# A change to a kernel

A Trainium2 kernel in Tile. Each change is traced through the code before it is run; then its result is given, and at the end why.

## The inputs

From the reference program:

~~~python
D_MODEL = 1024
BATCH = 1
SEQ = 512
DEPTH = 1
MLA_HEADS = 8
MLA_Q_LORA = 256
MLA_KV_LORA = 128
MLA_NOPE = 64
MLA_ROPE = 32
MLA_V = 64
MLA_QK = MLA_NOPE + MLA_ROPE
MLA_WIDTH = MLA_HEADS * MLA_V
ROPE_THETA = 10000.0
FOX_HEADS = 8
FOX_HEAD_DIM = 64
FOX_WIDTH = FOX_HEADS * FOX_HEAD_DIM
Q_BLOCK = 128
IN_SPLIT_SIZES = (MLA_Q_LORA, MLA_KV_LORA, MLA_ROPE, FOX_WIDTH, FOX_WIDTH, FOX_WIDTH, FOX_HEADS, D_MODEL, D_MODEL)
IN_COLS = MLA_Q_LORA + MLA_KV_LORA + MLA_ROPE + 3 * FOX_WIDTH + FOX_HEADS + 2 * D_MODEL
N_EXPERTS = 64
N_GROUPS = 8
TOPK_GROUPS = 4
TOP_K = 6
D_EXPERT = 256
D_SHARED = 256
ROUTED_SCALE = 2.5
EXPERT_BLOCK = 128
N_MOD = 6
NORM_EPS = 1e-6
NEG_INF = -1e30
HEAD_DIM = 64
H_NSA = 4
H_DIL = 6
H_SB = 6
DIL_PAIRS = ((128, 1), (512, 4), (2048, 16))
N_DIL_GROUPS = len(DIL_PAIRS)
H_PER_DIL = H_DIL // N_DIL_GROUPS
CMP_LEN = 32
CMP_STRIDE = 16
CMP_HIDDEN = 128
SEL_BLOCK = 64
SEL_TOPK = 16
WIN_NSA = 512
D_FF = 4 * D_MODEL
RMS_EPS = 1e-6
def setup_inputs(seed=0):
    out = dict(first_inputs(seed))
    for name, value in second_inputs(seed + 1).items():
        if name != "x":
            out[name + "_2"] = value
    return out
def setup_inputs(seed=0):
    import zlib
    import numpy as np
    out = dict(_drawn_inputs(seed))
    spreads = {}
    factors = {'g_mix_norm': 3.141,
     'g_q_lat': 8.0,
     'g_kv_lat': 6.682,
     'norm_mix_2': 4.624,
     'norm_mlp_2': 3.387,
     'qk_gain_nsa_2': 8.0,
     'qk_gain_dil_2': 8.0,
     'cmp_pe_2': 2.871}
    for name, (base, spread) in spreads.items():
        noise = np.random.default_rng([zlib.crc32(name.encode()), seed]).standard_normal(out[name].shape)
        drawn = base * np.exp(spread * noise) if base else spread * noise
        out[name] = jnp.asarray(drawn.astype(out[name].dtype))
    for name, factor in factors.items():
        out[name] = (out[name] * factor).astype(out[name].dtype)
    return out
~~~

## The kernel

This version passes the check below. Parts that the changes do not touch are left out, as marked.

~~~python
import math
from contextlib import ExitStack
from itertools import chain, islice
import numpy as np
import concourse.bass as bass
import concourse.tile as tile
from concourse import mybir
from concourse.bass import ds
from concourse._compat import with_exitstack
F32 = mybir.dt.float32
F32R = mybir.dt.float32r
BF = mybir.dt.bfloat16
# ... lines 13 to 17 left out
T, D, NCH = 512, 1024, 4
KC = D // 128
NEG = -1e30
EPS = 1e-6
def const_table():
# ... lines 23 to 39 left out
    for g, (w, r) in enumerate(((128, 1), (512, 4), (2048, 16))):
# ... lines 41 to 47 left out
class Kern:
    def __init__(self, ctx, tc, I, out):
        self.ctx, self.tc, self.nc, self.I, self.out = ctx, tc, tc.nc, I, out
        self.keep = ctx.enter_context(tc.tile_pool(name="keep", bufs=1))
# ... lines 52 to 62 left out
    def acc(self, name="acc"):
        return self.ps.tile([128, 512], F32, name=name, tag="acc", bufs=4)
    def sps(self, name="s"):
        return self.ps.tile([128, 512], F32, name=name, tag="s", bufs=2)
    def tps(self, name="t"):
        return self.ps.tile([128, 512], F32, name=name, tag="t", bufs=2)
    def split(self, src, hi, lo):
        self.nc.scalar.activation(hi, src, AF.Copy)
# ... lines 71 to 84 left out
    def split_w(self, r, after=None, k0=None):
# ... lines 86 to 96 left out
    def split_gain(self, src, hi, lo, k0):
        for k in range(src.shape[1]):
            g = self.gcol[:, k0 + k:k0 + k + 1]
            self.nc.scalar.activation(hi[:, k], src[:, k], AF.Copy, scale=g)
# ... lines 101 to 127 left out
    def consts(self, between=()):
        between = iter(between)
        nc, keep, I = self.nc, self.keep, self.I
        self.cst = keep.tile([128, 8], F32, name="cst")
        nc.sync.dma_start(self.cst, I["cst"][:, :8])
        with self.tc.tile_pool(name="cs", bufs=1) as tp:
            jp = tp.tile([128, 128], I32, name="jp")
            nc.gpsimd.iota(jp, pattern=[[1, 128]], base=0, channel_multiplier=-1)
            self.ident = keep.tile([128, 128], F32, name="ident")
            nc.vector.tensor_scalar(self.ident, jp[:, :128], 0.0, None, op0=OP.is_equal)
            self.identb = keep.tile([128, 128], BF, name="identb")
            nc.vector.tensor_copy(self.identb, self.ident)
            self.cmask = keep.tile([128, 128], BF, name="cmask")
            nc.vector.tensor_scalar(self.cmask, jp[:, :128], 0.0, NEG, op0=OP.is_gt, op1=OP.mult)
            self.before = keep.tile([128, 128], BF, name="before")
            nc.vector.tensor_scalar(self.before, jp[:, :128], 0.0, None, op0=OP.is_gt)
            self.onesb = keep.tile([128, 128], BF, name="onesb")
            nc.vector.memset(self.onesb, 1.0)
            self.ones = keep.tile([128, 128], F32, name="ones")
            nc.vector.memset(self.ones, 1.0)
        self.eps = keep.tile([128, 1], F32, name="eps")
        nc.vector.memset(self.eps, EPS)
        rows = self.keep.tile([96, 128], F32, name="rows")
        nc.vector.memset(rows, 0.0)
        self.col0 = {}
        at = 0
        for name in ("c", "g_mix_norm", "g_q_lat", "g_kv_lat", "norm_mix_2", "norm_mlp_2"):
            a = I[name].rearrange("o (r p) -> (o r) p", p=128)
            nc.sync.dma_start(rows[at:at + a.shape[0], :], a)
            self.col0[name] = at
            at += a.shape[0]
            next(between, None)
        for _ in between:
            pass
        pc = self.tps()
        nc.tensor.transpose(pc[:, :96], rows, self.ident[:96, :96])
        self.cols = keep.tile([128, 96], F32, name="cols")
        nc.vector.tensor_copy(self.cols, pc[:, :96])
        self.cond = keep.tile([128, 8], F32, name="cond")
        self.act_last = nc.scalar.activation(self.cond, self.cols[:, :8], AF.Silu)
    def col(self, name, j):
        return self.cols[:, self.col0[name] + j:self.col0[name] + j + 1]
    def mod_load(self, half, k2):
        r = self.raw(2048).rearrange("p (k g n) -> p k g n", k=2, g=2)
        w = self.I["w_mod"][0].rearrange("(k p) n -> p k n", p=128)
        for g in range(2):
            c0 = g * D + half * 512
            self.nc.sync.dma_start(r[:, :, g, :], w[:, 2 * k2:2 * k2 + 2, c0:c0 + 512])
            yield r
    def mod_first(self, pool, half, p):
        nc, I = self.nc, self.I
        if half == 0:
            self.condb = pool.tile([128, KC, 32], F32, name="condb")
            self.nc.scalar.activation(self.condb, self.cond[:, :, None].to_broadcast([128, KC, 32]), AF.Copy)
        for g in range(2):
            nc.tensor.matmul(p[32 * g:32 * g + 32], self.ones[0:1, 0:32], self.brow[:, 2 * g + half, :], start=True, stop=False)
        for k2 in range(4):
            r = self.modr.pop(0) if self.modr else list(self.mod_load(half, k2))[0]
            for u in range(2):
                k = 2 * k2 + u
                for g in range(2):
                    self.mod_last = nc.tensor.matmul(p[32 * g:32 * g + 32], self.condb[:, k, :], r[:, u, g, :],
                                                     start=False, stop=(k == KC - 1))
            yield
        sm = pool.tile([64, 512], F32, name="msm", tag="w2k", bufs=4)
        nc.vector.tensor_copy(sm, p[:64])
        t = self.tps()
        for j in range(4):
            nc.tensor.transpose(t[:, j * 64:(j + 1) * 64], sm[:, j * 128:(j + 1) * 128], self.ident[:64, :64])
        mc = pool.tile([128, 2, 4], F32, name="mc", bufs=2)
        nc.vector.tensor_copy(mc, t[:, :256].rearrange("p (j g r) -> p g j r", j=4, g=2)[:, :, :, 0])
        yield mc
    def mod_steps(self, j, acc):
        nc, I = self.nc, self.I
        w = I["w_mod"][0]
        def step(q):
            if q == 0:
                nc.gpsimd.memset(acc, 0.0)
                nc.sync.dma_start(acc[0:1, :], I["b_mod"][:, j * D:(j + 1) * D])
            r = self.load_w(w, j * D, D, 2 * q, 2)
            for u in range(2):
                k = 2 * q + u
# ... lines 210 to 220 stand in the diff
        v = self.nc.vector
        v.tensor_scalar(y.bitcast(I32), ms.bitcast(I32), -0.5, 1597463007.0, op0=OP.mult, op1=OP.add)
        v.tensor_scalar(ms, ms, -0.5, None, op0=OP.mult)
        for _ in range(3):
            v.tensor_tensor(t, y, y, op=OP.mult)
            v.tensor_tensor(t, t, ms, op=OP.mult)
            v.scalar_tensor_tensor(y, t, 1.5, y, op0=OP.add, op1=OP.mult)
    def rstd(self, srcs, st, scr, width=D, after=None):
        nc, n = self.nc, len(srcs)
        for j, src in enumerate(srcs):
            d = nc.scalar.activation(scr(j), src, AF.Square, accum_out=st[:, j:j + 1])
            if after is not None:
                self.order(after, d)
        ms = st[:, 0:n]
        nc.vector.tensor_scalar(ms, ms, 1.0 / width, EPS, op0=OP.mult, op1=OP.add)
        self.rsqrt(st[:, 2 * n:3 * n], ms, st[:, n:2 * n])
        return [st[:, 2 * n + j:2 * n + j + 1] for j in range(n)]
    def softmax_p(self, wk, s_ps, n):
        nc = self.nc
        st = wk.tile([128, 4], F32, name="st", tag="st", bufs=12)
        nc.vector.tensor_reduce(st[:, 1:2], s_ps[:, :n], axis=AX.X, op=OP.max, negate=True)
        P = wk.tile([128, 512], F32, name="P", tag="P", bufs=4)
        nc.scalar.activation(P[:, :n], s_ps[:, :n], AF.Exp, bias=st[:, 1:2], accum_out=st[:, 2:3])
        nc.vector.reciprocal(st[:, 3:4], st[:, 2:3])
        return P, st
    def to_pt(self, P, PT, i):
        nc = self.nc
        t = self.tps()
        for kb in range(i + 1):
            nc.tensor.transpose(t[:, kb * 128:(kb + 1) * 128], P[:, kb * 128:(kb + 1) * 128], self.ident)
        dst = PT[:, :i + 1, i * 128:(i + 1) * 128]
        src = t[:, :(i + 1) * 128].rearrange("p (k q) -> p k q", q=128)
        nc.scalar.activation(dst, src, AF.Copy)
    @staticmethod
    def run(g):
        for _ in g:
            pass
    @staticmethod
    def mix(g, *fs):
        f = chain(*fs)
        for _ in g:
            next(f, None)
        Kern.run(f)
    def causal_pair(self, wk, qs, ks, vs, o):
        nc = self.nc
        PTs = []
        for hs in range(2):
            PT = wk.tile([128, 4, 512], F32, name="PT", tag="PT", bufs=2)
            PTs.append(PT)
            for i in range(NCH):
                n = (i + 1) * 128
                s = self.sps()
                nc.tensor.matmul(s[:, :n], qs[hs][:, i * 128:n], ks[hs][:, :n], start=True, stop=False)
                nc.tensor.matmul(s[:, i * 128:n], self.identb, self.cmask, start=False, stop=True)
                P, st = self.softmax_p(wk, s, n)
                nc.vector.tensor_scalar(P[:, :n], P[:, :n], st[:, 3:4], None, op0=OP.mult)
                self.to_pt(P, PT, i)
                yield
        po = self.acc("po")
        for kb in range(NCH):
            for hs in range(2):
                nc.tensor.matmul(po[hs * 64:(hs + 1) * 64, kb * 128:], vs[hs](kb), PTs[hs][:, kb, kb * 128:],
                                 start=(kb == 0), stop=(kb == NCH - 1))
        self.split(po, o.hi, o.lo)
    def rope_pos(self, pool):
        self.pos = pool.tile([128, 512], I32, name="ri", tag="w2k", bufs=4)
        self.rowcast(self.pos, self.I["positions"])
    def rope_tables(self, pool):
        nc, pi = self.nc, self.pos
        tab = pool.tile([128, 4, 512], F32, name="rope", tag="o2")
        ang = tab[:, 0, :]
        nc.vector.tensor_copy(ang, pi)
        nc.vector.tensor_scalar(ang, ang, self.cst[:, 0:1], None, op0=OP.mult)
        outs = []
        magic = 12582912.0
        c1 = 6.28125
        rest = 2 * math.pi - c1
        c2 = float(np.float32(np.round(rest * 2 ** 20) / 2 ** 20))
        c3 = float(np.float32(rest - c2))
        for name, off in (("cos", 0.25), ("sin", 0.0)):
# ... lines 301 to 305 left out
            nc.vector.scalar_tensor_tensor(r, kk, -c1, ang, op0=OP.mult, op1=OP.add)
# ... lines 307 to 316 left out
    def phase_a(self, ffn):
# ... lines 318 to 321 left out
        hp = right.enter_context(tc.tile_pool(name="ah", bufs=1, side="right"))
# ... lines 323 to 332 left out
        def early():
            for k2 in range(2):
                for g, r in enumerate(self.mod_load(0, k2)):
# ... lines 336 to 362 left out
        st = ap.tile([128, 12], F32, name="xst")
# ... lines 364 to 368 left out
        def h_cols(half, p):
# ... lines 370 to 374 left out
            for j in range(4):
                k = 4 * half + j
                t = self.tps()
# ... lines 378 to 381 left out
                if j % 2:
                    nc.scalar.activation(f, t, AF.Identity, scale=scc[:, j:j + 1], bias=mc[:, 0, j:j + 1])
# ... lines 384 to 411 left out
        def fox_qk(g, parts=(0, 1), bank=self.acc, rows=None):
            for tl, base, row in [((fqt, 416, 64), (fkt, 928, 65))[j] for j in parts]:
                wb = self.stream(w, base + g * 256, 256)
                for j in range(2):
# ... lines 416 to 421 left out
                    nc.scalar.activation(t[0:64, 0, :], p[0:64], AF.Copy, scale=sc)
                    nc.scalar.activation(t[0:64, 1, :], p[64:128], AF.Copy, scale=sc)
# ... lines 424 to 442 left out
        nc.vector.tensor_scalar(ls[:, 0:4], ls[:, 0:4], 1.0 / 256, EPS, op0=OP.mult, op1=OP.add)
        nc.vector.tensor_scalar(ls[:, 4:8], ls[:, 4:8], 1.0 / 128, EPS, op0=OP.mult, op1=OP.add)
# ... lines 445 to 448 left out
        for c in range(NCH):
            nc.vector.tensor_scalar(lat[:, c, 0:256], ps[c][:, 0:256], ls[:, 16 + c:17 + c], None, op0=OP.mult)
            nc.scalar.activation(lat[:, c, 256:384], ps[c][:, 256:384], AF.Copy, scale=ls[:, 20 + c:21 + c])
            nc.scalar.activation(lat[:, c, 384:416], ps[c][:, 384:416], AF.Copy)
            nc.vector.tensor_tensor(lf[:, c, :], ps[c][:, 416:424], bf, op=OP.add)
        for j, (o, jo, gn, gj) in enumerate(((qlat, 0, "g_q_lat", 0), (qlat, 1, "g_q_lat", 1), (kvlat, 0, "g_kv_lat", 0))):
            t = self.tps()
# ... lines 456 to 460 left out
        t = self.tps()
# ... lines 462 to 471 left out
        pk = self.tps()
# ... lines 473 to 475 left out
        nc.scalar.activation(kpe[64:96], pk[64:96], AF.Copy)
# ... lines 477 to 479 left out
        def forget():
# ... lines 481 to 485 left out
            nc.scalar.activation(e, e, AF.Exp, scale=-1.0)
            nc.scalar.activation(e, e, AF.Ln, bias=1.0)
            nc.vector.scalar_tensor_tensor(z, lf, 0.0, e, op0=OP.min, op1=OP.subtract)
            pF = self.tps()
# ... lines 490 to 493 left out
            nc.scalar.activation(Fp, pF[:8], AF.Copy)
            nc.scalar.activation(Fn, pF[:8], AF.Copy, scale=-1.0)
# ... lines 496 to 517 left out
        for pr in range(4):
# ... lines 519 to 527 left out
            for u in range(2):
# ... lines 529 to 535 left out
                nc.scalar.activation(qt[0:64, u, :], p[0:64], AF.Copy, scale=msc)
# ... lines 537 to 543 left out
            self.act_last = nc.scalar.activation(kt[0:64, 0, :], p[0:64], AF.Copy)
            nc.vector.tensor_copy(kt[0:64, 1, :], p[64:128])
            if pr == 0:
                nc.scalar.activation(kt[64:96, 0, :], kpe[64:96], AF.Copy)
                nc.scalar.activation(kt[64:96, 1, :], kpe[64:96], AF.Copy)
            else:
                nc.gpsimd.tensor_copy(kt[64:96], kpe[64:96, None, :].to_broadcast([32, 2, 512]))
            if pr % 2:
                v_t.append(unit("vm").rearrange("p a (b n) -> p (a b) n", n=256))
                for c in range(NCH):
# ... lines 554 to 557 left out
                    nc.scalar.activation(v_t[g][:, c, :], p[:, :256], AF.Copy)
# ... lines 559 to 573 left out
        def fox_v(g):
# ... lines 575 to 577 left out
            for c in range(NCH):
# ... lines 579 to 585 left out
                nc.scalar.activation(fv[:, c, :], p[:, :256], AF.Copy)
# ... lines 587 to 589 left out
        def gates(b):
# ... lines 591 to 593 left out
            for j in range(2):
                p = self.acc()
                yield from self.proj_parts(p, wb, slice(j * 128, (j + 1) * 128), hT)
                nc.scalar.activation(t[:, j, :], p, AF.Tanh, scale=0.5)
# ... lines 598 to 619 left out
        for b in range(4):
            wa = self.stream(I["w_o_mla"][0], b * 256, 256, nk=4)
            wf = self.stream(I["w_o_fox"][0], b * 256, 256, nk=4)
            for j in range(2):
# ... lines 624 to 633 left out
                nc.scalar.activation(mg.hi[:, m, :], f, AF.Copy, scale=0.5)
# ... lines 635 to 640 left out
        xr = self.xres
        with tc.tile_pool(name="wo", bufs=1, side="right") as wo:
# ... lines 643 to 648 left out
            for half in range(2):
                ps = [self.acc() if half == 0 or j > 1 else self.sps() for j in range(4)]
                for kk in range(KC):
                    if half == 0 and kk == 4:
                        self.rowcast(mgate, self.modd[0:1, :])
                    if kk == 4:
                        for i in (2 * half, 2 * half + 1):
                            nc.sync.dma_start(xr[:, i, :], I["x"][0, i * 128:(i + 1) * 128, :])
# ... lines 657 to 672 left out
                for c in range(2):
                    for n in range(2):
# ... lines 675 to 677 left out
                        x = xr[:, 2 * half + c, s]
# ... lines 679 to 710 left out
    def parts(self, p):
        a, out = 0, []
        for j, n in enumerate(self.kind(p)[0]):
# ... lines 714 to 719 left out
    def open_head(self):
# ... lines 721 to 724 left out
        hp = self.hp = self.hd.enter_context(self.tc.tile_pool(name="bh", bufs=1))
# ... lines 726 to 734 left out
    def head_loads(self, which=None):
        for j, (t, name) in enumerate(((self.wro, "w_router"), (self.wsg, "w_sh_gate"), (self.wsu, "w_sh_up"))):
            if which in (None, 0) and j == 0 or which in (None, 1) and j == 1 or which in (None, 3) and j == 2:
                self.nc.sync.dma_start(t.rearrange("p (h k) n -> p h k n", h=2), self.I[name][0].rearrange("(h p k) n -> p h k n", h=2, k=4))
    def ffn_norm(self, half):
        nc, hp, hT = self.nc, self.hp, self.h2T
        xr = [self.xres[:, 2 * half + c, :] for c in range(2)]
        np_ = self.np
        st = np_.tile([128, 6], F32, name="st2", bufs=2)
        scr = np_.tile([128, D], F32, name="scr2")
        rs = self.rstd(xr, st, lambda j: scr)
        for c in range(2):
            i = 2 * half + c
            h2 = np_.tile([128, D], F32, name="h2", bufs=2)
            nc.vector.scalar_tensor_tensor(h2, xr[c], rs[c], self.af, op0=OP.mult, op1=OP.mult)
            nc.vector.tensor_tensor(h2, h2, self.shf, op=OP.add)
            nc.sync.dma_start(self.h2d[i * 128:(i + 1) * 128, :], h2)
            for h in range(2):
                t = self.tps()
# ... lines 754 to 760 left out
                else:
                    nc.scalar.activation(hT[sl], t4, AF.Copy)
    BIG = 1e30
    def route_setup(self):
# ... lines 765 to 787 left out
        for n, share, ranks in self.KINDS:
            for j, a in enumerate(ranks or ()):
                if a is not None:
                    nc.gpsimd.tensor_copy(self.ranks[:, j, p:p + n], self.i64[:64, a:a + n])
            for j, a in enumerate(share):
# ... lines 793 to 851 left out
    def load_gu(self, r, sel, e, h):
        r = r.rearrange("p (u k n) -> p u k n", u=2, k=4)
        for u, name in enumerate(("w_exp_gate", "w_exp_up")):
# ... lines 855 to 883 left out
    def gather(self, xg, tok):
        return self.nc.gpsimd.indirect_dma_start(
            out=xg, out_offset=None, in_=self.h2d, in_offset=bass.IndirectOffsetOnAxis(ap=tok, axis=0),
            bounds_check=T - 1, oob_is_err=False)
    def slots_T(self, xg):
        nc, ep = self.nc, self.ep
        xT = ep.tile([128, KC, 128], F32, name="xT", bufs=2)
        for h in range(2):
            t = self.tps()
            for k in range(4):
                self.pe(nc.tensor.transpose(t[:, k * 128:(k + 1) * 128], xg.rearrange("q (h p k) -> q h k p", h=2, k=4)[:, h, k, :], self.ident))
# ... lines 895 to 897 left out
            else:
                nc.scalar.activation(xT[:, :4], t4, AF.Copy)
        return xT
    def expert_h(self, parts, xT, gate, name="hs"):
# ... lines 902 to 906 left out
        hs = ep.tile([128, 256], F32, name=name, bufs=2 if name == "hs" else 1)
        self.act_last = nc.scalar.activation(hs, pg[:, :256], AF.Silu)
        nc.vector.scalar_tensor_tensor(hs, hs, gate, pg[:, 256:], op0=OP.mult, op1=OP.mult)
        return hs
    def hidden_T(self, hs):
        nc, ep = self.nc, self.ep
        t = self.sps("ht")
        for j in range(2):
            self.pe(nc.tensor.transpose(t[:, j * 128:(j + 1) * 128], hs[:, j * 128:(j + 1) * 128], self.ident))
        hT = ep.tile([128, 2, 128], F32, name="hT")
        nc.scalar.activation(hT, t[:, :256].rearrange("p (j n) -> p j n", j=2), AF.Copy)
# ... lines 918 to 935 left out
    def combine(self, done, cs=range(NCH)):
        nc, xr = self.nc, self.xres
        for c in cs:
            for h in range(2):
                p = self.acc()
                s = slice(h * 512, (h + 1) * 512)
                for i, (S, y) in enumerate(done):
# ... lines 943 to 945 left out
                nc.vector.tensor_tensor(xr[:, c, s], xr[:, c, s], p, op=OP.add)
# ... lines 947 to 952 left out
    def phase_b(self):
        nc, tc, I = self.nc, self.tc, self.I
        xr, hT, hp = self.xres, self.h2T, self.hp
# ... lines 956 to 961 left out
        def load_fixed(p):
            es = self.FIXED[p]
            loads[p] = {j: [None] * 4 for j in range(len(es))}
            for h in range(2):
                for j, e in enumerate(es):
# ... lines 967 to 1005 left out
        for j in range(3):
            t = rt.tile([128, D], F32, name=f"xg{j}")
# ... lines 1008 to 1013 left out
        pp = self.tps()
# ... lines 1015 to 1025 left out
        def payload(pay, gate, scr):
            shp = list(gate.shape)
            ones = self.ones[:, None, :shp[2]].to_broadcast(shp)
            nc.scalar.activation(pay[..., 0], ipf[:, :, None].to_broadcast(shp), AF.Copy)
            for c in range(NCH):
                nc.scalar.activation(pay[:, c, :, 1], ones[:, c], AF.Copy, scale=float(c))
            nc.scalar.activation(pay[..., 2], ones, AF.Copy)
# ... lines 1033 to 1045 left out
        for j, src in enumerate((key, cnr)):
# ... lines 1047 to 1052 left out
        for p, es in enumerate(self.FIXED):
            for i, e in enumerate(es):
# ... lines 1055 to 1070 left out
        for p, es in enumerate(self.FIXED):
# ... lines 1072 to 1076 left out
        for name, src in (("pos", pos), ("gate", sco)):
            t = self.tps()
# ... lines 1079 to 1081 left out
            nc.scalar.activation(sT, t[:64], AF.Copy)
            t = self.tps()
# ... lines 1084 to 1086 left out
            nc.scalar.activation(o, t[:, :NCH * n2].rearrange("p (c b) -> p c b", c=NCH), AF.Copy)
# ... lines 1088 to 1091 left out
        nc.tensor.matmul(po[:n2, 1:2], lim2[0:1], self.ones[0:1, 0:1], start=True, stop=True)
# ... lines 1093 to 1105 left out
        nc.tensor.matmul(po[0:1, n2:n2 + 1], self.ones[:n2, 0:1], Po[:, n2:], start=True, stop=True)
# ... lines 1107 to 1121 left out
        self.ep = ep = ex.enter_context(tc.tile_pool(name="be", bufs=1))
# ... lines 1123 to 1134 left out
        for i, p in enumerate(ks[2] + ks[3] + ks[5]):
# ... lines 1136 to 1150 left out
        for i, p in enumerate(seq):
# ... lines 1152 to 1167 left out
        for n, (at, *r) in enumerate(stream):
# ... lines 1169 to 1187 left out
        down_at = {i: [c] for c, i in enumerate([i for i, p in enumerate(seq) if len(self.experts(p)) == 3][:NCH])}
# ... lines 1189 to 1196 left out
        def overflow():
# ... lines 1198 to 1200 left out
            with tc.If(more > 0):
                with tc.For_i(0, more) as q:
# ... lines 1203 to 1212 left out
                    with tc.For_i(0, nb) as _:
# ... lines 1214 to 1217 left out
                        xg = xo[:, :D]
                        nc.gpsimd.memset(xg, 0.0)
                        self.gather(xg, o1)
                        xT = self.slots_T(xg)
# ... lines 1222 to 1224 left out
                        hs = self.expert_h(parts, xT, o3, "ho")
                        self.combine([(self.pick(o2), self.expert_out(parts, self.hidden_T(hs)))])
# ... lines 1227 to 1232 left out
        for i, p in enumerate(seq):
# ... lines 1234 to 1238 left out
            (parts, hs), nxt = nxt, None
# ... lines 1240 to 1261 left out
            hT = self.hidden_T(hs)
# ... lines 1263 to 1265 left out
            for c in down_at.get(i, []):
                for n in range(2):
                    pd = self.acc()
                    s = slice(n * 512, (n + 1) * 512)
                    for k in range(2):
                        self.pe(nc.tensor.matmul(pd, hsT[:, k, c * 128:(c + 1) * 128], wd[:, k, s], start=(k == 0), stop=(k == 1)))
                    nc.vector.tensor_tensor(xr[:, c, s], xr[:, c, s], pd, op=OP.add)
            done.append((self.pick(tokf[:, p:p + 1]), self.expert_out(parts, hT, y)))
            for g in infos:
                self.run(g)
            issue(2 * i + 1)
        self.chain = None
        assert not stream
        g = self.hold.tile([128, self.RAW], F32, name="rawh", bufs=self.NP)
        self.gains = g[:, :D], g[:, D:]
        self.rowcast(self.gains[0], I["g_final"].rearrange("(o d) -> o d", o=1))
        self.rowcast(self.gains[1], I["norm_mix_2"])
        self.done, self.ex = done, ex
        bwx.close()
    def dve(self, d):
        if self.dchain:
            self.order(self.dchain[-1], d)
        self.dchain = [d]
        return d
    def act(self, d):
        if self.achain:
            self.order(self.achain[-1], d)
        self.achain = [d]
        return d
    def tail(self):
        nc, xr, hT = self.nc, self.xres, self.cT
        v, mm, pe, dve, act, ac = nc.vector, nc.tensor.matmul, self.pe, self.dve, self.act, nc.scalar.activation
        done, banks = self.done, {}
        self.banks = banks
        gfin, gmix = self.gains
        tlx = ExitStack()
        tl = tlx.enter_context(self.tc.tile_pool(name="tl", bufs=1, side="right"))
        st = tl.tile([128, 6, NCH], F32, name="nst")
        eps2 = tl.tile([128, 1], F32, name="eps2")
        nc.gpsimd.memset(eps2, EPS * EPS)
        xa = self.hold.tile([128, self.RAW], F32, name="rawh", bufs=self.NP)
        xb = tl.tile([128, 2 * D], F32, name="xb")
        xg = [t[:, j * D:(j + 1) * D] for t in (xa, xb) for j in range(2)]
        N = 396
        w = self.I["w_in_2"][0]
        raws = [self.load_w(w, 256, N, 4 * h, 4) for h in range(2)]
        self.kvp, wbs, lows, turned_ = [], [], [], {}
        self.chain, self.dchain, self.achain = [], [], [self.pin]
        for q in range(4):
            if q < 3:
                hi, lo = self.hilo(2 * N)
            else:
                r = self.raw(2048).bitcast(F32R)
                hi, lo = r[:, :2 * N], r[:, D:D + 2 * N]
            hi, lo = [t.rearrange("p (k n) -> p k n", n=N) for t in (hi, lo)]
            src = raws[q // 2][:, 2 * (q % 2):2 * (q % 2) + 2]
            nc.scalar.activation(hi, src, AF.Copy)
            lows.append((lo, src, hi))
            wbs.append(Split(hi, lo))
        def low(q):
            lo, src, hi = lows[q]
            dve(v.tensor_tensor(lo, src, hi.bitcast(F32), op=OP.subtract))
        def summed(c, h, i):
            self.partial(c, h, *done[i], i, self.acc if 0 < c < 3 else self.sps)
        def add(c, h):
            s = slice(h * 512, (h + 1) * 512)
            dve(v.tensor_tensor(xr[:, c, s], xr[:, c, s], banks.pop((c, h)), op=OP.add))
        def square(c):
            sq = tl.tile([128, D], F32, name="sq", bufs=1)
            act(ac(sq, xr[:, c, :], AF.Square, accum_out=st[:, 0, c:c + 1]))
        def scaled(c):
            dve(v.tensor_tensor(xg[c], xr[:, c, :], gfin, op=OP.mult))
        def square_g(c):
            sq = tl.tile([128, D], F32, name="sq", bufs=1)
            act(ac(sq, xg[c], AF.Square, accum_out=st[:, 1, c:c + 1]))
        def root(c, a, b, bias):
            l = tl.tile([128, NCH], F32, name="ln", bufs=2)
            n = c.stop - c.start
            act(ac(l[:, :n], st[:, a, c], AF.Ln, bias=bias, scale=1.0 / D))
            act(ac(st[:, b, c], l[:, :n], AF.Exp, scale=-0.5))
        def newton(c, a, b, add):
            t = st[:, 5, c]
            dve(v.tensor_scalar(st[:, a, c], st[:, a, c], -0.5 / D, -0.5 * add, op0=OP.mult, op1=OP.add))
# ... lines 1349 to 1358 stand in the diff
            dve(v.scalar_tensor_tensor(xn, xg[c], st[:, 3, c:c + 1], gmix, op0=OP.mult, op1=OP.mult))
            turned_[c] = xn
        def turned(c):
            ts = banks[c] = []
            for h in range(2):
                t = self.tps()
                for k in range(4):
                    kk = 4 * h + k
                    pe(nc.tensor.transpose(t[:, k * 128:(k + 1) * 128], turned_[c][:, kk * 128:(kk + 1) * 128], self.ident))
                ts.append(t.rearrange("p (k n) -> p k n", k=4))
        def part(c, h):
            return slice(None), slice(4 * h, 4 * h + 4), slice(c * 128, (c + 1) * 128)
        def high(c):
            for h in range(2):
                act(ac(hT.hi[part(c, h)], banks[c][h], AF.Copy))
        def rest(c):
            for h in range(2):
                dve(v.tensor_tensor(hT.lo[part(c, h)], banks[c][h], hT.hi[part(c, h)].bitcast(F32), op=OP.subtract))
        def products(c, low):
            cc = slice(c * 128, (c + 1) * 128)
            if not low:
                self.kvp.append(self.acc()[:, :N])
            p = self.kvp[c]
            for kk in range(KC):
                wb, k = wbs[kk // 2], kk % 2
                if low:
                    pe(mm(p, hT.hi[:, kk, cc], wb.lo[:, k], start=False, stop=(kk == KC - 1)))
# ... lines 1386 to 1396 stand in the diff
        low(0)
        add(0, 0)
        add(1, 0)
        low(1)
        add(0, 1)
        square(0)
# ... lines 1403 to 1408 stand in the diff
        scaled(1)
        square(1)
        turned(0)
        for h in range(2):
            for i in range(2):
                summed(3, h, i)
        high(0)
        square_g(1)
# ... lines 1417 to 1458 stand in the diff
        self.early.close()
    def turn_chunk(self, i, hT):
        nc = self.nc
        x = self.xres[:, i, :]
        for h in range(2):
            t = self.tps()
            for k in range(4):
                kk = 4 * h + k
                nc.tensor.transpose(t[:, k * 128:(k + 1) * 128], x[:, kk * 128:(kk + 1) * 128], self.ident)
            sl = (slice(None), slice(4 * h, 4 * h + 4), slice(i * 128, (i + 1) * 128))
            self.split(t.rearrange("p (k n) -> p k n", k=4), hT.hi[sl], hT.lo[sl])
    def qk_norm(self, pool, p, gcol, dst):
        nc = self.nc
        n = p.shape[-1]
        sq = pool.tile([128, 512], F32, name="qsq", tag="w2k", bufs=3)[:, :n]
        nc.scalar.activation(sq, p, AF.Square)
        tot = self.tps()
        nc.tensor.matmul(tot[:, :n], self.bd, sq, start=True, stop=True)
        r = pool.tile([128, 512], F32, name="qr", tag="w2k", bufs=3)[:, :n]
        nc.scalar.activation(r, tot[:, :n], AF.Ln, bias=self.eps, scale=1.0 / 64)
        nc.scalar.activation(r, r, AF.Exp, scale=-0.5)
        t = pool.tile([128, 512], F32, name="qt", tag="w2k", bufs=3)[:, :n]
        nc.vector.tensor_tensor(t, r, r, op=OP.mult)
        nc.scalar.activation(sq, tot[:, :n], AF.Identity, bias=self.eps, scale=1.0 / 64)
        nc.vector.scalar_tensor_tensor(t, sq, -0.5, t, op0=OP.mult, op1=OP.mult)
        nc.vector.scalar_tensor_tensor(r, t, 1.5, r, op0=OP.add, op1=OP.mult)
        for u in range(2):
            if dst[u] is None:
                continue
            s = slice(u * 64, (u + 1) * 64)
            nc.vector.scalar_tensor_tensor(dst[u], p[s], gcol[u][s], r[s], op0=OP.mult, op1=OP.mult)
    def open_c(self):
        nc, tc = self.nc, self.tc
        self.crx = ExitStack()
        self.rp, self.nraw = self.crx.enter_context(tc.tile_pool(name="cr", bufs=1, side="right")), 3
        self.chp = self.crx.enter_context(tc.tile_pool(name="chp", bufs=1, side="right"))
        hp = self.chp
        self.cT = Split(hp.tile([128, KC, T], F32R, name="c_hh", tag="hh"), hp.tile([128, KC, T], F32R, name="c_hl", tag="hl"))
        self.pin = nc.scalar.preload_act_table_set("natural_log_exp_and_others")
        self.order(self.act_last, self.pin)
    def phase_c(self):
        nc, tc, I = self.nc, self.tc, self.I
        ar = slice(0, None)
        xr, hp, hT = self.xres, self.chp, self.cT
        cx = ExitStack()
        cat = cx.enter_context(tc.tile_pool(name="cat", bufs=1, side="right")).tile([128, 6, T], F32, name="cat")
        w = I["w_in_2"][0]
        att = ExitStack()
        ap = att.enter_context(tc.tile_pool(name="ca", bufs=1))
        cst = I["cst"][:, 8:8 + 22 * 512].rearrange("p (a n) -> p a n", a=22)
        def w2k(name, dt=F32):
            return ap.tile([128, 512], dt, name=name, tag="w2k", bufs=3)
        def unit(name):
            return ap.tile([128, 2, 512], F32, name=name, tag="u4", bufs=6)
        bd = self.bd = ap.tile([128, 128], F32, name="bd")
        nc.vector.memset(bd, 0.0)
        nc.vector.memset(bd[0:64, 0:64], 1.0)
        nc.vector.memset(bd[64:128, 64:128], 1.0)
        g = ap.tile([128, 6], F32, name="gains")
        for u in range(2):
            nc.sync.dma_start(g[u * 64:(u + 1) * 64, 0:4], I["qk_gain_nsa_2"][0].rearrange("n d -> d n"))
            nc.sync.dma_start(g[u * 64:(u + 1) * 64, 4:6], I["qk_gain_dil_2"][0].rearrange("n d -> d n"))
        gq = ap.tile([128, 2], F32, name="gq")
        nc.vector.tensor_scalar(gq[:, 0:1], g[:, 0:1], 0.125, None, op0=OP.mult)
        nc.vector.tensor_scalar(gq[:, 1:2], g[:, 4:5], 0.125, None, op0=OP.mult)
        gk = ap.tile([128, 1], F32, name="gk")
        nc.vector.tensor_copy(gk[0:64], g[0:64, 2:3])
        nc.vector.tensor_copy(gk[64:128], g[64:128, 3:4])
        mk = []
        for j in range(3):
            f = w2k("mkf")
            nc.sync.dma_start(f, cst[:, 13 + j, :])
            m = ap.tile([128, 512], BF, name=f"mk{j}")
            nc.vector.tensor_copy(m, f)
            mk.append(m)
        cm = ap.tile([128, 4, 31], F32, name="cm")
        nc.sync.dma_start(cm, I["cst"][:, 8 + 22 * 512:].rearrange("p (c n) -> p c n", c=4))
        cmb = ap.tile([128, 124], BF, name="cmb")
        nc.vector.tensor_scalar(cmb, cm.rearrange("p c n -> p (c n)"), -1.0, -NEG, op0=OP.add, op1=OP.mult)
        smask = ap.tile([128, 128], BF, name="smask")
# ... lines 1539 to 1542 left out
        nc.vector.tensor_scalar(nones, self.ones, -1.0, None, op0=OP.mult)
# ... lines 1544 to 1556 left out
        def nsa_kv():
# ... lines 1558 to 1562 left out
            for c in range(NCH):
                nc.scalar.activation(kvc[:, c], ps[c][:, 0:128], AF.Copy)
                p4 = ps[c][:, 128:384].rearrange("p (s v d) -> p v s d", s=2, v=2)
                nc.vector.tensor_copy(ksw[:, c].rearrange("p (s d) -> p s d", s=2), p4[:, 0])
                nc.scalar.activation(kvt[:, c, 0:128].rearrange("p (s d) -> p s d", s=2), p4[:, 1], AF.Copy)
                nc.vector.tensor_scalar(gt[:, c, :], ps[c][:, 384:396], -80.0, None, op0=OP.max)
            nc.scalar.activation(gt, gt, AF.Exp, scale=-1.0)
# ... lines 1570 to 1574 left out
            t = self.tps()
# ... lines 1576 to 1579 left out
        def nsa_cmp(kvc):
# ... lines 1581 to 1590 left out
            t = self.tps()
# ... lines 1592 to 1594 left out
            t = self.tps()
# ... lines 1596 to 1621 left out
            nc.scalar.activation(tg, tg, AF.Exp, scale=-2.0 * math.sqrt(2.0 / math.pi))
# ... lines 1623 to 1625 left out
            t = self.tps()
# ... lines 1627 to 1667 left out
        def sb_fin(j, p):
            t = sb[j] = ap.tile([128, 512], F32, name=f"sqk{j}")
            nc.scalar.activation(t, p, AF.Copy, scale=0.125 if j < 3 else 1.0)
        def v_proj(c0, name):
# ... lines 1672 to 1681 left out
            for c in range(NCH):
                nc.scalar.activation(vt[:, c, :], ps[c][:, :384], AF.Copy)
            return vt
        def nsa_pair(pr, qt, ks, kvt, gt, kc, vc):
# ... lines 1686 to 1711 left out
            for u in range(2):
                t = self.tps()
# ... lines 1714 to 1738 left out
            nc.scalar.activation(cat[:, pr, :], po, AF.Copy)
        def dil_all(vt):
            po = self.acc("po")
            for i in range(NCH):
# ... lines 1743 to 1761 left out
                for st in sts:
                    nc.vector.tensor_reduce(st[:, 6:7], st[:, 0:3], axis=AX.X, op=OP.min)
                    nc.scalar.activation(st[:, 7:10], st[:, 0:3], AF.Exp, scale=-1.0, bias=st[:, 6:7])
# ... lines 1765 to 1768 left out
                for gr in range(3):
                    PTs = []
                    for u, st in enumerate(sts):
# ... lines 1772 to 1774 left out
                        t = self.tps()
# ... lines 1776 to 1779 left out
                        nc.scalar.activation(PT[:, :m // 128], src, AF.Copy)
# ... lines 1781 to 1787 left out
            nc.scalar.activation(cat[:, 2, :], po, AF.Copy)
        def sb_scores(pr):
# ... lines 1790 to 1792 left out
            for u in range(2):
                A, B, C = self.sps("sbA"), self.tps("sbB"), self.acc("sbC")
                ats.append([(A, 0), (B, 0), (C, 0), (B, 384)])
            blocks = ((1, True), (3, False), (2, True), (0, True))
            for kb, start in blocks:
                for u, at in enumerate(ats):
# ... lines 1799 to 1808 left out
        def sb_fail(at):
# ... lines 1810 to 1812 left out
            for kb, n in ((1, 512), (2, 256), (0, 512)):
# ... lines 1814 to 1816 left out
                nc.scalar.activation(e, e, AF.Exp, scale=-1.0)
# ... lines 1818 to 1824 left out
        def sb_sums(u, at, sp):
            mm = nc.tensor.matmul
            a = {}
            for kb, n in ((2, 256), (1, 512), (0, 512)):
# ... lines 1829 to 1835 left out
                for j, x in enumerate((sp[kb].hi, sp[kb].lo)):
# ... lines 1837 to 1840 left out
        def sb_pairs(prs, vt):
            ats = sb_scores(prs[0])
            yield
            for pr, nxt in zip(prs, prs[1:] + [None]):
# ... lines 1845 to 1855 left out
                nc.scalar.activation(cat[:, 3 + pr, :], po, AF.Copy)
# ... lines 1857 to 1890 left out
        def out_half(pool, name, act, nkk, half, fin, k0=0):
# ... lines 1892 to 1902 left out
            for c in range(2):
                i = 2 * half + c
                for n in range(2):
                    s = slice(n * 512, (n + 1) * 512)
                    nc.vector.tensor_tensor(xr[:, i, s], xr[:, i, s], ps[2 * c + n], op=OP.add)
# ... lines 1908 to 1915 left out
        def norm(i):
            self.turn_chunk(i, mT)
            ms, r2 = mst[:, 0, i:i + 1], mst[:, 1, i:i + 1]
            nc.scalar.activation(np_.tile([128, D], F32, name="sq", bufs=1), xr[:, i, :], AF.Square, accum_out=ms)
            nc.vector.tensor_scalar(ms, ms, 1.0 / D, EPS, op0=OP.mult, op1=OP.add)
# ... lines 1921 to 1937 left out
        for half in range(2):
# ... lines 1939 to 1954 left out
            for n in range(2):
# ... lines 1956 to 1965 left out
                for c in range(NCH):
                    nc.vector.scalar_tensor_tensor(xr[:, c, s], ps[c], mst[:, 1, c:c + 1], xr[:, c, s], op0=OP.mult, op1=OP.add)
                    if half:
                        nc.sync.dma_start(self.out[0, c * 128:(c + 1) * 128, s], xr[:, c, s])
# ... lines 1970 to 2028 left out
~~~

## The check

Each version is built for the chip and then run in the instruction-level simulator with its race detector on. The run must end, and the outputs must be finite and agree with the reference within bounds. A version can fail by a data race, a semaphore race, a deadlock, NaN or inf, wrong values, a read of memory that it has not written, or a refusal by the build. The simulator fills memory that was never written with NaN and refuses most reads of bytes that still belong to an earlier tile. Tile gives a tile its slot at its first write; tiles of one tag take their slots in the order in which the code first writes them, while other ready work may be reordered; a deadlock over slots is found when the kernel is built.

## Change 1, to the kernel above

~~~diff
--- before.py
+++ after.py
@@ -210,11 +210,12 @@
                 nc.vector.scalar_tensor_tensor(acc, r[:, u, :], self.cond[:, k:k + 1], acc,
                                                op0=OP.mult, op1=OP.add)
             if q == 3:
-                for n in range(2):
-                    p = self.tps()
-                    s = slice(n * 512, (n + 1) * 512)
-                    nc.tensor.matmul(p[0:1], self.ones[:, 0:1], acc[:, s], start=True, stop=True)
-                    nc.scalar.activation(acc[0:1, s], p[0:1], AF.Copy)
+                p = self.tps()
+                hs = [slice(n * 512, (n + 1) * 512) for n in range(2)]
+                for n, s in enumerate(hs):
+                    nc.tensor.matmul(p[32 * n:32 * n + 32], self.ones[:, 0:32], acc[:, s], start=True, stop=True)
+                for n, s in enumerate(hs):
+                    nc.scalar.activation(acc[0:1, s], p[32 * n:32 * n + 1], AF.Copy)
                 nc.sync.dma_start(self.modd[j - 2:j - 1, :], acc[0:1, :])
         return [lambda q=q: step(q) for q in range(4)]
     def rsqrt(self, y, ms, t):
@@ -1349,10 +1350,11 @@
             dve(v.tensor_tensor(t, st[:, b, c], st[:, b, c], op=OP.mult))
             dve(v.tensor_tensor(t, t, st[:, a, c], op=OP.mult))
             dve(v.scalar_tensor_tensor(st[:, b, c], t, 1.5, st[:, b, c], op0=OP.add, op1=OP.mult))
-        def stat(c):
+        def sums(c):
             c1 = slice(c, c + 1)
             dve(v.scalar_tensor_tensor(st[:, 2, c1], st[:, 0, c1], EPS, st[:, 1, c1], op0=OP.mult, op1=OP.add))
-            root(c1, 2, 3, eps2)
+        def stat(c):
+            root(slice(c, c + 1), 2, 3, eps2)
         def normed(c):
             newton(slice(c, c + 1), 2, 3, EPS * EPS)
             xn = tl.tile([128, D], F32, name="xn", bufs=2)
@@ -1386,11 +1388,8 @@
                 else:
                     pe(mm(p, hT.hi[:, kk, cc], wb.hi[:, k], start=(kk == 0), stop=False))
                     pe(mm(p, hT.lo[:, kk, cc], wb.hi[:, k], start=False, stop=False))
-        def finish(a):
-            c = slice(a, a + 2)
-            newton(c, 0, 4, EPS)
-            for c in range(a, a + 2):
-                act(ac(xr[:, c], xg[c], AF.Copy, scale=st[:, 4, c:c + 1]))
+        def final(c):
+            act(ac(xr[:, c], xg[c], AF.Copy, scale=st[:, 4, c:c + 1]))
         for c, h, i in ((0, 0, 0), (1, 0, 0), (0, 1, 0), (1, 1, 0), (0, 0, 1), (1, 0, 1), (2, 0, 0), (2, 1, 0),
                         (0, 1, 1), (1, 1, 1), (2, 0, 1), (2, 1, 1)):
             summed(c, h, i)
@@ -1403,6 +1402,7 @@
         scaled(0)
         square_g(0)
         add(1, 1)
+        sums(0)
         stat(0)
         add(2, 0)
         normed(0)
@@ -1417,42 +1417,49 @@
         rest(0)
         products(0, False)
         low(2)
+        sums(1)
         stat(1)
         add(2, 1)
         normed(1)
+        square(2)
         turned(1)
-        square(2)
+        scaled(2)
+        square_g(2)
+        products(0, True)
+        low(3)
+        sums(2)
         high(1)
-        scaled(2)
+        stat(2)
         rest(1)
-        square_g(2)
         products(1, False)
-        low(3)
-        products(0, True)
-        stat(2)
         root(slice(0, 2), 0, 4, self.eps)
         add(3, 0)
         normed(2)
         add(3, 1)
         turned(2)
+        products(1, True)
+        scaled(3)
+        high(2)
         square(3)
-        high(2)
-        products(1, True)
         rest(2)
-        scaled(3)
         square_g(3)
         products(2, False)
+        sums(3)
         stat(3)
-        finish(0)
+        newton(slice(0, 2), 0, 4, EPS)
         normed(3)
+        final(0)
+        final(1)
         turned(3)
         products(2, True)
-        root(slice(2, 4), 0, 4, self.eps)
         high(3)
         rest(3)
         products(3, False)
         products(3, True)
-        finish(2)
+        root(slice(2, 4), 0, 4, self.eps)
+        newton(slice(2, 4), 0, 4, EPS)
+        final(2)
+        final(3)
         self.chain = None
         tlx.close()
         self.ex.close()
~~~

### Trace

1. The diff, hunk by hunk.
 - Hunk 1 (`mod_steps`): one `tps` bank replaces two. Two matmuls write `p[0:32]` and `p[32:64]`, and two copies read rows 0 and 32 into `acc[0:1, s]`.
 - Hunk 2: `stat` is split into `sums` (VectorE, `st[:, 2]`) and `stat` (ScalarE root, `st[:, 3]`).
 - Hunk 3: `finish` becomes `final(c)`, with `newton` called separately.
 - Hunk 4: `sums(0)` is inserted before `stat(0)`.
 - Hunk 5: the tail schedule is reordered. It touches `sq` (1 slot), `xn` (2), `ln` (2), tag `t` (2 banks), tag `acc` (4 banks), `st`, `hT`, and the split weights `wbs[q].lo`.

2. Hunk 1, operands. `self.ones[:, 0:32]` is [128, 32] and `acc[:, s]` is [128, 512], so each output is 32 x 512 fp32, which is 2 KiB per partition and one bank. For n = 0 the output starts at partition 0, for n = 1 at 32, both legal column tile positions. Does the second `start=True` clear the first result? The Trainium skill's PSUM page says `first_mm` clears bits, not data, and only over the quadrants written. Quadrant 0 is untouched by the second matmul, and each group is one matmul with `stop=True`. This closes.

3. Hunk 1, ordering. Does a copy spoil an operand? The n = 0 copy writes `acc[0:1, 0:512]`, and the n = 1 matmul reads columns 512 to 1023 and precedes both copies. The n = 0 matmul, which reads columns 0 to 511, is a true dependency of that copy through `p`. Row 32 of `p` is a column sum identical to the other 31 rows of its quadrant, so reading `p[32:33]` gives the right value. ScalarE reads PSUM and writes SBUF, both allowed. The DMA to `self.modd` still follows both copies.

4. Hunks 2 to 4, statistics. `newton` overwrites `st[:, a, c]` in place, so is any sum read after being overwritten? `sums(0)` and `sums(1)` and `root(slice(0, 2), 0, 4, self.eps)` all come before `newton(slice(0, 2), 0, 4, EPS)`. `sums(2)`, `sums(3)` and `root(slice(2, 4), ...)` come before the second such `newton`. `square(2)` and `square_g(2)` precede `sums(2)`, and the same holds for chunk 3. `final(0)` follows the `newton` that finishes `st[:, 4, 0:2]`. `final(c)` overwrites `xr[:, c]` after its `square` and `scaled`. These names and values hold.

5. Hunk 5, slot order. The new sequence from `rest(0)` is: `products(0, False)`, `low(2)`, `sums(1)`, `stat(1)`, `add(2, 1)`, `normed(1)`, `square(2)`, `turned(1)`, `scaled(2)`, `square_g(2)`, `products(0, True)`, `low(3)`, `sums(2)`, `high(1)`, `stat(2)`, `rest(1)`, `products(1, False)`, and so on.
 - Tag `t`: `turned(1)` needs the two banks of `turned(0)`, whose readers `high(0)` and `rest(0)` come earlier. `turned(2)` follows `rest(1)`, and `turned(3)` follows `rest(2)`.
 - `xn`: `normed(2)` follows `turned(0)`, and `normed(3)` follows `turned(1)`.
 - Tag `acc`: the four sums of chunks 1 and 2 take the four banks, and `kvp[0]` to `kvp[3]` reuse them. `add(2, 1)`, the last release, comes before `products(1, False)`.
 - `sq` is touched only by ScalarE, in chain order.
 No slot waits on an instruction placed later.

6. Hunk 5, data of the chunks. `square(2)` follows `add(2, 0)` and `add(2, 1)`. `scaled(3)` and `square(3)` follow `add(3, 0)` and `add(3, 1)`. `products(1, True)` follows `high(1)`. Each `products(c, True)` follows its `products(c, False)`, which opened the bank with `start=(kk == 0)`. These close.

7. Hunk 5, the low weights. Who writes `wb.lo` before each low product? The only printed writer is `low(q)`: `dve(v.tensor_tensor(lo, src, hi.bitcast(F32), op=OP.subtract))`. The calls come as `low(0)`, `low(1)`, then `low(2)` after `products(0, False)`, and `low(3)`. The reader is `pe(mm(p, hT.hi[:, kk, cc], wb.lo[:, k], ...))` inside `for kk in range(KC)`, with `wb, k = wbs[kk // 2], kk % 2` and `KC = 8`. For `products(0, True)`:
 - kk = 0 reads `wbs[0].lo[:, 0]`, written by `low(0)`.
 - kk = 4 and 5 read `wbs[2].lo`, written by `low(2)`.
 - kk = 6 and 7 read `wbs[3].lo`, whose writer is `low(3)`.
 The old order was `low(3)`, then `products(0, True)`. The new order is `products(0, True)`, then `low(3)`. At kk = 6 the writer has not yet been issued in program order.

8. Could something order or fill those bytes anyway? Dependencies follow program order, so the matmul at kk = 6 does not wait on `low(3)`. Instead `low(3)` must wait for that read, as a write after a read. For q = 3 the buffer is `r = self.raw(2048).bitcast(F32R)`, with `hi = r[:, :2 * N]`, columns 0 to 791, and `lo = r[:, D:D + 2 * N]`, columns 1024 to 1815. The ScalarE copy writes only `hi`, so it gives the tile its slot but leaves columns 1024 to 1815 untouched. The body of `raw` is left out, and no printed line fills that half. The pool `cr` is opened in `open_c` shortly before, so the half holds either never-written bytes or an older tile's bytes.

9. What does the read do? kk = 6 takes `r[:, 1024:1420]` and kk = 7 takes `r[:, 1420:1816]`, as moving operands of 396 columns. Both lie entirely in the unwritten half. The read is a property of issue order rather than of timing, so it occurs on every schedule that respects the recorded dependencies. Later calls, `products(1, True)` to `products(3, True)`, follow `low(3)` and are sound.

10. Weighing: hunk 1, the split statistics and the slot order close. The swapped pair `products(0, True)` and `low(3)` does not, because two matmuls read the last quarter of the low weights before its only printed writer. The simulator would meet a read of unwritten or stale tile bytes there, before any NaN or wrong sum could reach an output. The forecast is a failure by that read.

Verdict before the run: it reads memory that it has not written, or goes out of bounds (chance of passing: 3 in 100).

### Result

The version read memory that it had not written, or went out of bounds.

~~~text
RuntimeError: Attempt to read data for sbuf tensor raw_9236 (id: 1122) accessed memory that's potentially conflicting with
  - raw_8731 (line 58, id: 1058)
~~~

## Trying a fix

Steps 7 and 8 found it: `raw_9236` is likely the fourth quarter's `raw` tile, whose unwritten `lo` half still counts as the earlier `raw_8731` (line 58, left out). `low(3)` must precede `products(0, True)`; swapping that pair keeps everything else.

~~~diff
--- before.py
+++ after.py
@@ -1426,6 +1426,6 @@
         scaled(2)
         square_g(2)
+        low(3)
         products(0, True)
-        low(3)
         sums(2)
         high(1)
~~~

With `low(3)` first, `wbs[3].lo` has its writer before kk = 6 and 7 read it, and the later low products follow too. The new wait runs from PE to VectorE: `low(3)` stands behind `scaled(2)`, which needs only earlier sums, so no cycle appears. The swap adds no tile. What remains is a fault in the reordered tail or the shared bank of `mod_steps` that the stopped run hid; both traced clean. Chance of passing: 90 in 100.

The patched version passed the check.

The run confirms that the order of `low(3)` and `products(0, True)` was the fault; the patched version was not run on a chip. The patch cures it: kk = 6 and 7 now depend on their writer. It gives up only the start of those products ahead of that subtract. The other hunks passed together, and no run tested one alone. The message names no line for `raw_9236`, and the body of `raw` is left out; but `low(3)` and `products(0, True)` share only the low half of the fourth quarter, so the swap bears the name out. The try's "needs only earlier sums" is too short: `scaled(2)` also reads `gfin`, and `dve` puts it behind `normed(1)`, which reads what ScalarE wrote in `stat(1)`. All of these stand earlier in program order, so there is still no cycle.

## Why change 1 failed

The deciding rule comes from the check: most reads of bytes that still belong to an earlier tile are refused, as this one was. Dependencies follow program order, so only a writer placed before the read can feed it. Before the change, `low(3)` stood above `products(0, True)` and gave those bytes to the new tile first.

The result on a chip would be harmed: by the code, the first chunk's accumulation would take leftover bytes in place of the low weights for kk = 6 and 7 (not run).

The trace in hindsight. The trace's forecast of a failure by that read was right. Step 7 decided it, by setting `products(0, True)` against `low(3)` and expanding `wbs[kk // 2]`; steps 8 and 9 gave the columns, and their arithmetic holds. Step 8's "opened in `open_c` shortly before" rests on a call site left out, as is the body of `raw`. Its open choice between never-written and older bytes is settled by the message in favour of an older tile's. The patched version differs from the failing one only in this order, so the check met no fault in the `mod_steps` bank sharing, the `sums` split or the slot order that steps 2 to 6 closed.

To carry over. When a reordering moves a loop of products across the calls that fill its operands piece by piece, expand the loop's indices to the last trip and check that the writer of each piece, here `low(3)` for kk = 6 and 7, still stands before it in program order.
